# A change to a kernel

A Trainium2 kernel in Tile for eight cores. Each change is traced through the code before it is run; then its result is given, and at the end why.

## The inputs

From the reference program:

~~~python
D_MODEL = 1024
BATCH = 1
SEQ = 512
DEPTH = 1
N_META = 16
RET_HEADS = 4
RET_QK_HEAD = 128
RET_V_HEAD = 256
RET_CHUNK = 128
ROPE_BASE = 10000.0
HY_WIDTH = D_MODEL
HY_SHORT_CONV = 3
HY_EMB_DIM = 33
HY_FILTER_ORDER = 64
HY_FAST_DECAY_PCT = 0.3
HY_SLOW_DECAY_PCT = 1.5
HY_DECAY_TARGET = 1e-2
N_EXPERTS = 16
EC_CAPACITY = 2
D_FF_EXPERT = 2 * D_MODEL
RMS_EPS = 1e-6
RET_QK_W = RET_HEADS * RET_QK_HEAD
RET_V_W = RET_HEADS * RET_V_HEAD
IN_SPLITS = (RET_QK_W, RET_QK_W, RET_V_W, RET_V_W, 3 * HY_WIDTH, D_MODEL, D_MODEL)
IN_PROJ_W = sum(IN_SPLITS)
kernel_name = 'hybrid_retention_hyena_ecmoe_encoder'
~~~

The reference program's inputs, by name, type and shape, before any split over the cores:

~~~text
x: bfloat16 [1, 512, 1024]
meta_tokens: bfloat16 [16, 1024]
norm1_g: bfloat16 [1, 1024]
w_in: bfloat16 [1, 1024, 8192]
ret_decay_fwd: bfloat16 [1, 4]
ret_decay_bwd: bfloat16 [1, 4]
ret_head_norm_g: bfloat16 [1, 1024]
w_ret_out: bfloat16 [1, 1024, 1024]
hy_conv_w: bfloat16 [1, 3, 3072]
hy_conv_b: bfloat16 [1, 3072]
hy_filt_w1: bfloat16 [1, 33, 64]
hy_filt_b1: bfloat16 [1, 64]
hy_filt_w2: bfloat16 [1, 64, 64]
hy_filt_b2: bfloat16 [1, 64]
hy_filt_w3: bfloat16 [1, 64, 64]
hy_filt_b3: bfloat16 [1, 64]
hy_filt_freq: bfloat16 [1, 64]
hy_filt_w4: bfloat16 [1, 64, 2048]
hy_skip: bfloat16 [1, 1024]
w_hy_out: bfloat16 [1, 1024, 1024]
w_o: bfloat16 [1, 1024, 1024]
norm2_g: bfloat16 [1, 1024]
w_router: bfloat16 [1, 1024, 16]
w_exp_gate: bfloat16 [1, 16, 1024, 2048]
w_exp_up: bfloat16 [1, 16, 1024, 2048]
w_exp_down: bfloat16 [1, 16, 2048, 1024]
final_norm_g: bfloat16 [1024]
~~~

## The kernel

This version passes the check below. Parts that the changes do not touch are left out, as marked.

~~~python
import contextlib
import math
import ml_dtypes
import numpy as np
import concourse.bass as bass
import concourse.tile as tile
from concourse import mybir
T = 528
D = 1024
NE = 16
CAP = 66
FF = 2048
NCORE = 8
EPS = 1e-6
BF = mybir.dt.bfloat16
F16 = mybir.dt.float16
F32 = mybir.dt.float32
ALU = mybir.AluOpType
ACTF = mybir.ActivationFunctionType
AX = mybir.AxisListType
C8 = ("core_a", "core_b", "hbm")
K_D = 0
K_CA = 5
K_SA = 10
K_CAN = 15
K_TOK = 20
K_INV = 25
K_MB = 30
K_MBV = 31
K_ID = 32
K_SEL = K_ID + 128
K_FE = K_SEL + 66
K_SGN = K_FE + 66
K_WS = K_SGN + 1
K_WB = K_WS + 5
K_EPS = K_WB + 5
NCF = K_EPS + 1
NW1 = 5
NW2 = 9
MAGIC = 12582912.0
TWO_PI = 2.0 * math.pi
class Placed:
    def __init__(self, pool, order=(), base=0):
        self.pool, self.at, self.end = pool, {}, base
        for name, size in order:
            self.place(name, size)
    def place(self, key, size):
        self.at[key] = self.end
        self.end += (size + 31) // 32 * 32
    def tile(self, shape, dt, name, tag=None, bufs=1):
        key = tag or name
        size = int(np.prod(shape[1:])) * (4 if dt == F32 else 2)
        if key not in self.at:
            self.place(key, ((size + 31) // 32 * 32) * bufs)
        kw = dict(tag=tag) if tag else {}
        return self.pool.tile(list(shape), dt, name=name, bufs=bufs, offset=self.at[key], **kw)
def input_shard_spec():
    return {
        "w_hy_out": (None, None, C8),
        "w_o": (None, None, C8),
        "hy_skip": (None, C8),
        "w_router": (None, C8, None),
        "final_norm_g": (C8,),
        "w_exp_gate": (None, C8, None, None),
        "w_exp_up": (None, C8, None, None),
        "w_exp_down": (None, C8, None, None),
    }
def _tables():
    p = np.arange(128)
    t = np.arange(T, dtype=np.float64)
    tn = t / (T - 1)
    fr = np.linspace(1e-4, 15, 16)
    a2 = (2 * np.pi * t / T)[:, None] * fr[None, :]
    feat = np.concatenate([tn[:, None], np.cos(a2), -np.sin(a2)], -1).T
    cf = np.zeros((NCORE, 128, NCF), np.float32)
    for r in range(NCORE):
        for j in range(5):
            n = 128 * j + p
            th = np.pi * (2 * n + 1) / 1056
            sc = -2.0 / 1056 * (n < T)
            cf[r, :, K_CA + j] = np.cos(th / 2) * sc
            cf[r, :, K_SA + j] = np.sin(th / 2) * sc
            cf[r, :, K_CAN + j] = -np.cos(th / 2) * sc
            tok = 16 + n if j < 4 else p
            cf[r, :, K_TOK + j] = tok
            cf[r, :, K_D + j] = (r % 2) * 264.0
            if j == 4:
                cf[r, :, K_INV + j] = np.where(p < 16, 0.0, 10000.0)
        cf[r, :, K_MB] = math.log(128.0 ** -0.5)
        cf[r, :, K_MBV] = np.where(p < 16, math.log(128.0 ** -0.5), -30000.0)
        cf[r, :, K_ID:K_ID + 128] = np.eye(128)
        for i in range(50):
            cf[r, i, K_SEL + 16 + i] = 1.0
        for i in range(16):
            cf[r, (66 if r == 0 else 50) + i, K_SEL + i] = 1.0
        cf[r, :, K_SGN] = 1.0 - 2.0 * (p % 2)
        cf[r, 0:33, K_FE:K_FE + 66] = feat[:, 66 * r:66 * r + 66]
    inv = 10000.0 ** (-np.arange(64) / 64.0)
    ang = inv[:, None] * t[None, :]
    cos, sin = np.cos(ang), np.sin(ang)
    mx, mn = math.log(1e-2) / 0.3, math.log(1e-2) / 1.5
    deltas = np.abs(np.linspace(mn, mx, D))
    for r in range(NCORE):
        for j in range(5):
            n = 128 * j + p
            ok = n < T
            tt = np.where(ok, n / (T - 1), 0.0)
            cf[r, :, K_WS + j] = -tt * (deltas[1] - deltas[0])
            cf[r, :, K_WB + j] = np.where(ok, -tt * deltas[128 * r], -30000.0)
    cf[:, :, K_EPS] = EPS
    ch = np.concatenate([cos, sin], 1).astype(np.float16)
    k = np.arange(T)
    ph = np.pi * ((np.outer(2 * k + 1, 2 * k + 1)) % 4224) / 2112
    dft = (-np.cos(ph)).astype(np.float16)
    dft0 = np.ascontiguousarray(dft[:512].reshape(4, 128, T).transpose(1, 0, 2))
    dft1 = np.ascontiguousarray(dft[512:])
    return cf, ch, dft0, dft1
def kernel(tc: tile.TileContext, ins: dict, outs: list) -> None:
    nc = tc.nc
    G = [list(range(8))]
    pid = nc.partition_id()
    half = pid % 2
    head = pid // 2
    cf_np, ch_np, dft0_np, dft1_np = _tables()
    cf_d = nc.inline_tensor(cf_np, name="cfd")
    ch_d = nc.inline_tensor(ch_np, name="chd")
    dft0_d = nc.inline_tensor(dft0_np, name="dftd0")
    dft1_d = nc.inline_tensor(dft1_np, name="dftd1")
    V, S, P, TE = nc.vector, nc.scalar, nc.gpsimd, nc.tensor
    sync_dep = mybir.DependencyInfo(mybir.DependencyClass.Sync, mybir.DependencyReason.DATA)
    ET = mybir.EngineType
    with contextlib.ExitStack() as es:
# ... lines 133 to 135 left out
        def big(name="big", bufs=3):
            return ps.tile([128, 2, 512], F32, tag="big", bufs=bufs, name=name)
        def flat(t):
            return t[:].rearrange("p a b -> p (a b)")
        def small(shape=(128, 512), dt=F32, name="small"):
            return ps.tile(list(shape), dt, tag="small", bufs=2, name=name)
        def warm(n, k=512, wmat=None, pw_=None):
            if pw_ is None:
                pw_ = small(name="warm")
            if wmat is None:
                wmat = wo[:].rearrange("p c f -> p (c f)")
            for _ in range(n):
                TE.matmul(pw_[:, 0:k], wmat[:, 0:128], wmat[:, 0:k], start=True, stop=True)
        def rsqrt(out, in_):
            S.activation(out, in_, ACTF.Ln)
            S.activation(out, out, ACTF.Exp, scale=-0.5)
        LNEXP, SILU = "natural_log_exp_and_others", "silu_and_others"
        evXF = sb.tile([128, 8, 8, 66], F16, name="evXF")
# ... lines 154 to 156 left out
        evHD = sb.tile([64, 640], F16, name="evHD")
        evHDv = evHD[:, 0:T].rearrange("p (r f) -> p r f", r=8)
        evA = sb.tile([128, 8, 528], F16, name="evA")
        evAh = evA[:].rearrange("p r f -> p (r f)")[:, 0:8 * 264].rearrange("p (r f) -> p r f", r=8)
        evBH = sb.tile([128, 8, 640], F16, name="evBH")
        evB = evBH[:, :, 0:528]
        evH = evBH[:].bitcast(BF)
        evH4 = sb.tile([128, 8, 128], BF, name="evH4")
        P.memset(evH4[:], 0.0)
        evM = sb.tile([128, 8, 528], F16, name="evM")
        evP = sb.tile([128, 8, 85], F32, name="evP")
        evG = sb.tile([CAP, 8, 4], F32, name="evG")
        evY0 = sb.tile([CAP, 8, 128], BF, name="evY0")
        evY1 = sb.tile([CAP, 8, 128], BF, name="evY1")
        area = es.enter_context(tc.sbuf_pool(name="area", bufs=1))
# ... lines 172 to 176 left out
        ea = Placed(area, (
            ("hx", 2048), ("xn", 2048), ("wu1", 2048), ("wkk", 2048), ("wq", 2048),
            ("hTq", 4224), ("wu2", 2048), ("wv", 4096), ("ch", 2112), ("win", 1280), ("wu0", 2048), ("mk", 5280),
            ("v", 2560), ("PT", 2640), ("kT", 1056), ("qT", 528), ("sg", 2112), ("osq", 1056), ("rso", 1056), ("csq", 1056)))
        def allgather(ev, mine, i, pat="R p c f -> S p (R c) f"):
            cc.remote_dma_broadcast_einops(ev, mine, remote_sem=sems[i], repeat=pat,
                                           sizes=dict(p=16, q=8) if "q" in pat else None)
            cc.wait_inc(sems[i], 16, acquire=[ev])
        S.preload_act_table_set(LNEXP)
        dft = ea.tile([128, 2, 5, 640], F16, name="dft")
        S.dma_start(out=dft[:, 0, 0:2, 0:T], in_=dft0_d[:, 0:2, :])
        hx = ea.tile([82, D], BF, name="hx")
# ... lines 189 to 192 left out
        cf = sb.tile([128, NCF], F32, name="cf")
        nc.sync.dma_start(out=cf[:], in_=cf_d[bass.ds(pid, 1), :, :].rearrange("a p f -> (a p) f"))
        prm0 = ea.tile([32, 128], BF, name="prm0")
        V.memset(prm0[:], 0.0)
        prm = ea.tile([32, 128], BF, name="prm")
        V.memset(prm[:], 0.0)
        S.dma_start(out=prm0[0:8, :], in_=ins["norm1_g"][0].rearrange("(c p) -> c p", p=128))
        mlp = ea.tile([64, 192], BF, name="mlp")
        mlpb = ea.tile([64, 4], BF, name="mlpb")
        mk = ea.tile([128, 5, 264], F32, name="mk")
        mk2 = ea.tile([128, 5, 264], F32, name="mk2", tag="xn2")
        P.iota(mk[:, 0:4, :], pattern=[[-128, 4], [1, 264]], base=-16, channel_multiplier=-1, allow_small_or_imprecise_dtypes=True)
        P.iota(mk[:, 4, :], pattern=[[1, 264]], base=0, channel_multiplier=-1, allow_small_or_imprecise_dtypes=True)
        dec = ea.tile([128, 2], BF, name="dec")
        P.dma_start(out=dec[:, 0:1], in_=ins["ret_decay_fwd"][0:1, bass.ds(head, 1)].to_broadcast([128, 1]))
        P.dma_start(out=dec[:, 1:2], in_=ins["ret_decay_bwd"][0:1, bass.ds(head, 1)].to_broadcast([128, 1]))
        dcol = ea.tile([128, 128], F32, name="dcol")
        P.iota(dcol[:], pattern=[[1, 128]], base=0, channel_multiplier=0, allow_small_or_imprecise_dtypes=True)
        P.dma_start(out=mlp[0:33, 0:64], in_=ins["hy_filt_w1"][0])
        for i, n in ((0, "hy_filt_b1"), (3, "hy_filt_freq")):
# ... lines 213 to 215 left out
        def wdma(out, in_, depth=5):
            d = nc.sync.dma_start(out=out, in_=in_)
            if len(hist) >= depth:
                tc.add_manual_dep(d.ins, hist[-depth].ins.name, sync_dep, reason="pace")
            while after:
                tc.add_manual_dep(d.ins, after.pop().ins.name, sync_dep, reason="exchange first")
            hist.append(d)
        holds = {}
        after = []
        def hold(i, hh):
            if (i, hh) in holds:
                after.append(holds[i, hh])
        def wload(name, off, n):
            t = ea.tile([128, 8, n], BF, name=name)
            wdma(t[:], win_t[:, :, off])
            return t
        wu = [None] * 3
        wu[1] = wload("wu1", bass.ds(pid * 128 + 4096, 128), 128)
        wkk = wload("wkk", bass.ds(head * 128 + 512, 128), 128)
        wdma(dft[:, 0, 2:4, 0:T], dft0_d[:, 2:4, :])
        nc.sync.dma_start(out=mlp[:, 64:128], in_=ins["hy_filt_w2"][0])
        nc.sync.dma_start(out=mlp[:, 128:192], in_=ins["hy_filt_w3"][0])
        for i, n in ((1, "hy_filt_b2"), (2, "hy_filt_b3")):
            nc.sync.dma_start(out=mlpb[:, i:i + 1], in_=ins[n][0].rearrange("(p o) -> p o", o=1))
        st = ea.tile([82, 4], F32, name="st")
        xn = ea.tile([82, D], F16, name="xn")
        S.activation(xn[:, 0:560], hx[:, 0:560], ACTF.Square, accum_out=st[:, 0:1])
        V.scalar_tensor_tensor(xn[:, 560:D], hx[:, 560:D], 1.0, hx[:, 560:D], ALU.mult, ALU.mult, accum_out=st[:, 3:4])
        V.tensor_tensor(st[:, 1:2], st[:, 0:1], st[:, 3:4], ALU.add)
        S.activation(st[:, 2:3], st[:, 1:2], ACTF.Ln, scale=1.0 / D, bias=cf[0:82, K_EPS:K_EPS + 1])
        S.activation(st[:, 2:3], st[:, 2:3], ACTF.Exp, scale=-0.5)
        id16 = ea.tile([128, 128], F16, name="id16")
        V.tensor_copy(id16[:], cf[:, K_ID:K_ID + 128])
        idb = ea.tile([32, 32], BF, name="idb")
        V.tensor_copy(idb[:], cf[0:32, K_ID:K_ID + 32])
        sel = ea.tile([82, 66], F16, name="sel")
        V.tensor_copy(sel[:], cf[0:82, K_SEL:K_SEL + 66])
        win = ea.tile([128, 640], F16, name="win")
        for j in range(5):
            S.activation(win[:, 128 * j:128 * j + 128], dcol[:], ACTF.Exp, scale=cf[:, K_WS + j:K_WS + j + 1],
                         bias=cf[:, K_WB + j:K_WB + j + 1])
        pp = small([128, 1024], BF, name="pp")
        TE.transpose(pp[:, 0:32], prm0[:], idb[:])
        V.tensor_scalar(xn[:], hx[:], st[:, 2:3], None, ALU.mult)
        pf = sb.tile([128, 40], F32, name="pf")
        V.tensor_copy(pf[:, 0:8], pp[:, 0:8])
        hxT = ea.tile([128, 8, 66], F16, name="hxT")
        for hh in range(2):
            px = small(name="pxT")
            for c in range(4):
                TE.matmul(px[:, 66 * c:66 * c + 66], xn[:, 128 * (4 * hh + c):128 * (4 * hh + c) + 128], sel[:], start=True, stop=True)
            hx_op = V.tensor_tensor(hxT[:, 4 * hh:4 * hh + 4, :], px[:, 0:264].rearrange("p (c f) -> p c f", c=4),
                            pf[:, 4 * hh:4 * hh + 4].unsqueeze(2).to_broadcast([128, 4, 66]), ALU.mult)
        allgather(evXF[:], hxT[:], 0, "R p c f -> S p c R f")
        V.memset(evHD[:, T:640], 0.0)
        ones1 = sb.tile([1, 128], BF, name="ones1")
        V.memset(ones1[:], 1.0)
        ones_b = sb.tile([128, 128], BF, name="ones_b")
        V.memset(ones_b[:], 1.0 / 256)
        wg = wload("wg", bass.ds(head * 256 + 2048, 256), 256)
        tc.add_manual_dep(hist[-1].ins, hx_op.ins.name, sync_dep, reason="exchange first")
        nc.sync.dma_start(out=prm[8:17, :],
                          in_=ins["hy_conv_w"][0].rearrange("k (s f) -> (k s) f", s=3)[:, bass.ds(pid * 128, 128)])
        nc.sync.dma_start(out=prm[17:20, :], in_=ins["hy_conv_b"][0].rearrange("(s f) -> s f", s=3)[:, bass.ds(pid * 128, 128)])
        P.dma_start(out=prm[20:21, :], in_=ins["hy_skip"][:, :])
        P.dma_start(out=prm[21:22, :], in_=ins["norm2_g"][0:1, bass.ds(pid * 128, 128)])
        nc.sync.dma_start(out=prm[22:30, :], in_=ins["norm2_g"][0].rearrange("(c p) -> c p", p=128))
        retg = ea.tile([128, 2], BF, name="retg")
        P.dma_start(out=retg[:], in_=ins["ret_head_norm_g"][0, bass.ds(head * 256, 256)].rearrange("(p o) -> p o", o=2))
        w4 = ea.tile([64, 2, 128], BF, name="w4")
        wdma(w4[:], ins["hy_filt_w4"][0].rearrange("k (i f) -> k i f", i=2)[:, :, bass.ds(pid * 128, 128)])
        wq = wload("wq", bass.ds(head * 128, 128), 128)
        ch = ea.tile([128, 1056], F16, name="ch")
        wdma(ch[0:64, :], ch_d[:, :])
        wu[2] = wload("wu2", bass.ds(pid * 128 + 5120, 128), 128)
        wv = wload("wv", bass.ds(head * 256 + 1024, 256), 256)
        wu[0] = wload("wu0", bass.ds(pid * 128 + 3072, 128), 128)
        cosk, sink = ch[:, 0:T], ch[:, T:2 * T]
        P.tensor_copy(ch[64:128, 0:T], ch[0:64, 0:T])
        P.tensor_scalar(ch[64:128, T:2 * T], ch[0:64, T:2 * T], -1.0, None, ALU.mult)
        P.memset(dft[:, :, 0:4, T:640], 0.0)
        V.memset(dft[:, :, 4, :], 0.0)
        wdma(dft[0:16, 0, 4, 0:T], dft1_d[:, :])
        wro = ea.tile([128, 2, D], BF, name="wro", tag="wg")
        wdma(wro[:], ins["w_ret_out"][0, bass.ds(head * 256, 256), :].rearrange("(p s) f -> p s f", s=2))
        wga = wload("wga", bass.ds(pid * 128 + 6144, 128), 128)
        wgb = wload("wgb", bass.ds(pid * 128 + 7168, 128), 128)
        who = sb.tile([128, 8, 128], BF, name="who")
        wdma(who[:], ins["w_hy_out"][0].rearrange("(p c) f -> p c f", p=128))
        xo = sb.tile([128, 5, 128], BF, name="xo")
        V.memset(xo[:, 4, :], 0.0)
        wdma(xo[:, 0:4, :], xin.rearrange("(j p) f -> p j f", p=128)[:, :, bass.ds(pid * 128, 128)])
        P.dma_start(out=xo[0:16, 4, :], in_=ins["meta_tokens"][:, bass.ds(pid * 128, 128)])
        wo = sb.tile([128, 8, 128], BF, name="wo")
        wdma(wo[:], ins["w_o"][0].rearrange("(p c) f -> p c f", p=128))
        wrb = sb.tile([128, NE], BF, name="wrb")
        P.dma_start(out=wrb[:], in_=ins["w_router"][0])
        gfb = sb.tile([128, 128], BF, name="gfb")
        gfr = sb.tile([1, 128], BF, name="gfr")
        P.dma_start(out=gfr[:], in_=ins["final_norm_g"].rearrange("(o f) -> o f", o=1))
# ... lines 316 to 323 left out
        def wpiece(i, pool):
            e, f4, m = pieces[i]
            sh = [128, 8, 512] if m < 2 else [128, 4, 1024]
            t = area.tile(sh, BF, name="wa%d" % i, offset=8192 * pool) if isinstance(pool, int) else \
                pool.tile(sh, BF, tag="w", name="w")
# ... lines 329 to 347 left out
        lgt = ea.tile([128, 8], F32, name="lgt")
# ... lines 349 to 353 left out
        mlpf = ea.tile([64, 196], F32, name="mlpf")
# ... lines 355 to 360 left out
        def win_cols(j):
            return slice(16 + 128 * j, 144 + 128 * j) if j < 4 else slice(0, 128)
        def proj(w, wsel=slice(0, 128)):
            f = flat(big("pj"))
            for a, b in ((0, 512), (512, T)):
                for c in range(8):
                    TE.matmul(f[:, a:b], w[:, c, wsel], hT[:, c, a:b], start=(c == 0), stop=(c == 7))
            return f
        S.preload_act_table_set(SILU)
        hd = cf[0:33, K_FE:K_FE + 66]
        hd3 = ea.tile([64, 1, 66], F16, name="hd3")
        def layer(l, hd):
            kdim = 64 if l else 33
            pm = small(name="pm")
            TE.matmul(pm[0:64, 0:66], mlpf[0:kdim, 64 * l:64 * l + 64], hd, start=True, stop=True)
            va = ea.tile([64, 66], F32, tag="mlpv", name="va", bufs=2)
            vn = ea.tile([64, 66], F32, tag="mlpn", name="vn", bufs=2)
            V.tensor_scalar(va[:], pm[0:64, 0:66], mlpf[:, 192 + l:193 + l], mlpf[:, 195:196], ALU.add, ALU.mult)
            V.tensor_scalar(vn[:], va[:], 1.0 / TWO_PI, MAGIC, ALU.mult, ALU.add)
            V.tensor_scalar(vn[:], vn[:], MAGIC, -TWO_PI, ALU.subtract, ALU.mult)
            V.tensor_tensor(va[:], va[:], vn[:], ALU.add)
            V.tensor_scalar(va[:], va[:], 3.1415925, -3.1415925, ALU.min, ALU.max)
            if l == 2:
                S.activation(hd3[:, 0, :], va[:], ACTF.Sin)
                return None
            hdt = ea.tile([64, 66], F32, tag="mlph", name="hdt", bufs=2)
            S.activation(hdt[:], va[:], ACTF.Sin)
            return hdt[:]
# ... lines 389 to 392 left out
        hTq = ea.tile([128, 8, 264], F16, name="hTq")
# ... lines 394 to 396 left out
        hd2 = layer(1, hd1)
        pp2 = small([128, 1024], BF, name="pp2")
        TE.transpose(pp2[:, 0:32], prm[:], idb[:])
        V.tensor_copy(pf[:, 8:32], pp2[:, 8:32])
# ... lines 401 to 404 left out
        uct = ea.tile([128, 3, T], F16, name="uct")
        uc = [uct[:, s, :] for s in range(3)]
        def conv(s, f):
            S.activation(uc[s], f[:, 0:T], ACTF.Identity, bias=pf[:, 17 + s:18 + s], scale=pf[:, 11 + s:12 + s])
            conv_side(s, f)
        def conv_side(s, f):
            V.scalar_tensor_tensor(uc[s][:, 1:T], f[:, 0:T - 1], pf[:, 8 + s:9 + s], uc[s][:, 1:T], ALU.mult, ALU.add)
            V.scalar_tensor_tensor(uc[s][:, 0:T - 1], f[:, 1:T], pf[:, 14 + s:15 + s], uc[s][:, 0:T - 1], ALU.mult, ALU.add)
        sg = ea.tile([128, 2, 264], F32, name="sg")
        pg = big("pg")
        wg_s = wg[:].rearrange("p c (f s) -> p c s f", s=2)
        for s in range(2):
            for c in range(8):
                TE.matmul(pg[:, s, 0:264], wg_s[:, c, s, :], hTq[:, c, :], start=(c == 0), stop=(c == 7))
        S.activation(uc[1], f1[:, 0:T], ACTF.Identity, bias=pf[:, 18:19], scale=pf[:, 12:13])
        S.activation(sg[:], pg[:, :, 0:264], ACTF.Silu)
        layer(2, hd2)
        allgather(evHDv, hd3[:], 1)
        conv_side(1, f1)
        S.preload_act_table_set(LNEXP)
        csq = ea.tile([128, 2, 264], F16, name="csq")
        V.tensor_copy(csq[:, 0, :], cosk[:, bass.ds(half * 264, 264)])
        V.tensor_copy(csq[:, 1, :], sink[:, bass.ds(half * 264, 264)])
        hw = ea.tile([128, 5, 2, 128], F16, name="hw")
        hpm = ea.tile([128, 5, 2, 128], F16, name="hpm")
        def filt(j):
            pm = flat(big("pw"))
            TE.matmul(pm[:, 0:256], evHD[:, 128 * j:128 * j + 128], w4[:].rearrange("p a b -> p (a b)"), start=True, stop=True)
            V.tensor_tensor(hw[:, j, :, :], pm[:, 0:256].rearrange("p (a b) -> p a b", a=2),
                            win[:, 128 * j:128 * j + 128].unsqueeze(1).to_broadcast([128, 2, 128]), ALU.mult)
        kT = ea.tile([128, T], F16, name="kT")
        qT = ea.tile([128, 264], F16, name="qT")
        rt = ea.tile([128, 4, T], F16, name="rt", tag="xn2")
        def rotate(dst, f, n, cos_, sin_, slot):
            t1 = rt[:, slot, :]
            t2 = rt[:, slot + 1, :]
            V.tensor_tensor(t1[:, 0:n], f[:, 0:n], cos_(slice(0, 128)), ALU.mult)
            V.tensor_tensor(t2[0:64, 0:n], f[64:128, 0:n], sin_(slice(64, 128)), ALU.mult)
            V.tensor_tensor(t2[64:128, 0:n], f[0:64, 0:n], sin_(slice(0, 64)), ALU.mult)
            V.tensor_tensor(dst, t1[:, 0:n], t2[:, 0:n], ALU.add)
        fk = proj(wkk)
        pq = big("pq")
        for c in range(8):
            TE.matmul(pq[:, 0, 0:264], wq[:, c, :], hTq[:, c, :], start=(c == 0), stop=(c == 7))
        rotate(kT[:], fk, T, lambda p: cosk[p, :], lambda p: sink[p, :], 0)
        f2 = proj(wu[2])
        rotate(qT[:], flat(pq), 264, lambda p: csq[p, 0, :], lambda p: csq[p, 1, :], 2)
        conv(2, f2)
        S.activation(mk[:, 0:4, :], mk[:, 0:4, :], ACTF.Exp, bias=cf[:, K_MB:K_MB + 1])
        S.activation(mk[:, 4, :], mk[:, 4, :], ACTF.Exp, bias=cf[:, K_MBV:K_MBV + 1])
        z = ea.tile([128, 640], F16, name="z")
        P.memset(z[:, T:640], 0.0)
        V.tensor_tensor(z[:, 0:T], uc[1], uc[2], ALU.mult)
        for j in range(5):
            m = slice(0, 128) if j < 4 else slice(0, 16)
            P.tensor_scalar(dft[m, 1, j, 0:T], dft[m, 0, j, 0:T][:, ::-1],
                            cf[m, K_SGN:K_SGN + 1], None, ALU.mult)
        v = ea.tile([128, 5, 256], F16, name="v")
        for j in range(5):
            pv_ = small(name="pv_")
            for c in range(8):
                TE.matmul(pv_[:, 0:256], hT[:, c, win_cols(j)], wv[:, c, :], start=(c == 0), stop=(c == 7))
            S.copy(v[:, j, :], pv_[:, 0:256])
            filt(j)
        PT = ea.tile([128, 5, 264], F16, name="PT")
        def scores(j):
            pS = small(name="pS")
            TE.matmul(pS[:, 0:264], kT[:, win_cols(j)], qT[:], start=True, stop=True)
            V.tensor_tensor(PT[:, j, :], pS[:, 0:264], mk[:, j, :], ALU.mult)
        scores(0)
        scores(1)
        f0 = proj(wu[0])
        scores(2)
        pz = small([128, 1024], F16, name="pz")
        for j in range(5):
            TE.transpose(pz[:, 128 * j:128 * j + 128], z[:, 128 * j:128 * j + 128], id16[:])
        zT = ea.tile([128, 640], F16, name="zT")
        S.copy(zT[:], pz[:, 0:640])
        scores(3)
        scores(4)
        V.memset(hw[0:1, 0, 1, :], 0.0)
        V.tensor_tensor(hpm[:, :, 0, :], hw[:, :, 0, :], hw[:, :, 1, :], ALU.add)
        V.tensor_tensor(hpm[:, :, 1, :], hw[:, :, 0, :], hw[:, :, 1, :], ALU.subtract)
        for s in range(2):
            V.tensor_scalar(sg[:, s, :], sg[:, s, :], pf[:, 32 + s:33 + s], None, ALU.mult)
        Gs = ea.tile([128, 2, 5, 128], F16, name="Gs")
        Zs = ea.tile([128, 2, 5, 128], F16, name="Zs")
        def zspec(w):
            f = flat(big("zf"))
            for kt in range(5):
                for j in range(5):
                    TE.matmul(f[:, 128 * kt:128 * kt + 128], dft[:, w, j, 128 * kt:128 * kt + 128],
                              zT[:, 128 * j:128 * j + 128], start=(j == 0), stop=(j == 4))
            S.copy(Zs[:, w, :, :], f[:, 0:640].rearrange("p (a b) -> p a b", a=5))
# ... lines 499 to 503 left out
        osq = ea.tile([128, 2, 264], BF, name="osq")
        S.activation(osq[:], po[:, :, 0:264], ACTF.Square)
        V.tensor_tensor(sg[:], po[:, :, 0:264], sg[:], ALU.mult)
        zspec(0)
        pn = small(name="pn")
        for s in range(2):
            TE.matmul(pn[:, 0:264], ones_b[:], osq[:, s, :], start=(s == 0), stop=(s == 1))
        rso = ea.tile([128, 264], F32, name="rso")
        V.tensor_scalar(rso[:], pn[:, 0:264], EPS, None, ALU.add)
        rsqrt(rso[:], rso[:])
        At = ea.tile([128, 1, T], F16, name="At", tag="hxT")
        for s in range(2):
            V.tensor_tensor(At[:, 0, 264 * s:264 * s + 264], sg[:, s, :], rso[:], ALU.mult)
        def spectrum(kt):
            pc = small(name="pc")
            for w in range(2):
                for j in range(5):
                    TE.matmul(pc[:, 256 * w:256 * w + 256], dft[:, w, j, 128 * kt:128 * kt + 128],
                              hpm[:, j, :, :].rearrange("p a b -> p (a b)"), start=(j == 0), stop=(j == 4))
            t1 = ea.tile([128, 2, 128], F32, tag="gt", name="t1", bufs=2)
            S.activation(t1[:, 0, :], pc[:, 0:128], ACTF.Identity, scale=cf[:, K_CA + kt:K_CA + kt + 1])
            S.activation(t1[:, 1, :], pc[:, 128:256], ACTF.Identity, scale=cf[:, K_SA + kt:K_SA + kt + 1])
            V.scalar_tensor_tensor(Gs[:, 0, kt, :], pc[:, 256:384], cf[:, K_SA + kt:K_SA + kt + 1], t1[:, 0, :], ALU.mult, ALU.add)
            V.scalar_tensor_tensor(Gs[:, 1, kt, :], pc[:, 384:512], cf[:, K_CAN + kt:K_CAN + kt + 1], t1[:, 1, :], ALU.mult, ALU.add)
        Y = ea.tile([128, 2, 5, 128], F16, name="Y")
        tm = ea.tile([128, 4, 5, 128], F16, name="tm")
        zspec(1)
        Ap = ea.tile([128, 8, 264], F16, name="Ap", tag="xn2")
        def retention_out(g):
            pap = big("pap")
            for i in range(2):
                n = 2 * g + i
                for s2 in range(2):
                    TE.matmul(pap[:, i, 0:264], wro[:, s2, 128 * n:128 * n + 128], At[:, 0, 264 * s2:264 * s2 + 264],
                              start=(s2 == 0), stop=(s2 == 1))
            S.copy(Ap[:, 2 * g:2 * g + 2, :], pap[:, :, 0:264])
        for kt in range(5):
            spectrum(kt)
            if kt:
                retention_out(kt - 1)
            if kt in (2, 4):
                a, b = (0, 3) if kt == 2 else (3, 5)
                V.tensor_tensor(tm[:, 0, a:b], Zs[:, 0, a:b], Gs[:, 0, a:b], ALU.mult)
                V.tensor_tensor(tm[:, 1, a:b], Zs[:, 0, a:b], Gs[:, 1, a:b], ALU.mult)
                V.tensor_tensor(tm[:, 2, a:b], Zs[:, 1, a:b], Gs[:, 1, a:b], ALU.mult)
                V.tensor_tensor(tm[:, 3, a:b], Zs[:, 1, a:b], Gs[:, 0, a:b], ALU.mult)
                V.tensor_tensor(Y[:, 0, a:b], tm[:, 0, a:b], tm[:, 2, a:b], ALU.add)
                V.tensor_tensor(Y[:, 1, a:b], tm[:, 3, a:b], tm[:, 1, a:b], ALU.subtract)
        conv(0, f0)
        ga = sb.tile([128, 2, T], F16, name="ga")
        S.preload_act_table_set(SILU)
        f = proj(wga)
        S.activation(ga[:, 0, :], f[:, 0:T], ACTF.Tanh, scale=0.5)
        cc.remote_dma_broadcast_einops(evAh, Ap[:], remote_sem=sems[2], rearrange="R p S d -> S p R d")
        cc.wait_inc(sems[2], 16, acquire=[evAh])
        Bt = sb.tile([128, 1, T], F16, name="Bt", tag="bf")
        bt = ea.tile([128, T], F16, name="bt")
        HV = ((0, 272), (272, T))
        for i, (a, b) in enumerate(HV):
            py = big("py")
            for w in range(2):
                for kt in range(5):
                    TE.matmul(py[:, 0, 0:b - a], Y[:, w, kt, :], dft[:, w, kt, a:b], start=(w == 0 and kt == 0), stop=(w == 1 and kt == 4))
            V.scalar_tensor_tensor(bt[:, a:b], z[:, a:b], pf[:, 20:21], py[:, 0, 0:b - a], ALU.mult, ALU.add)
            holds[7, 3] = V.tensor_tensor(Bt[:, 0, a:b], bt[:, a:b], uc[0][:, a:b], ALU.mult)
            allgather(evB[:, :, a:b], Bt[:, 0, a:b], (3, 12)[i], "R (p q) f -> S (R p) q f")
        f = proj(wgb)
        S.activation(ga[:, 1, :], f[:, 0:T], ACTF.Tanh, scale=0.5)
        S.preload_act_table_set(LNEXP)
        ra = Placed(area, base=NW2 * 8192)
        la = Placed(area, base=NW2 * 8192)
        idx_b = sb.tile([128, 128], BF, name="idx_b")
        V.tensor_copy(idx_b[:], cf[:, K_ID:K_ID + 128])
        m1f = ra.tile([128, T], F32, name="m1")
        as_ = ra.tile([128, 2, T], F32, name="as_")
        hv = evAh.rearrange("p (h s) f -> p h (s f)", h=4)
        for i in range(2):
            V.tensor_tensor(as_[:, i, :], hv[:, 2 * i, :], hv[:, 2 * i + 1, :], ALU.add)
        V.tensor_tensor(as_[:, 0, :], as_[:, 0, :], as_[:, 1, :], ALU.add)
        V.scalar_tensor_tensor(m1f[:], ga[:, 0, :], 1.0, as_[:, 0, :], ALU.add, ALU.mult)
        Mt = sb.tile([128, 1, T], F16, name="Mt")
        m2 = ra.tile([128, T], F32, name="m2", tag="m2")
        for i, (a, b) in enumerate(HV):
            pb = small(name="pb")
            for c in range(8):
                TE.matmul(pb[:, 0:b - a], who[:, c, :], evB[:, c, a:b], start=(c == 0), stop=(c == 7))
            V.scalar_tensor_tensor(m2[:, a:b], ga[:, 1, a:b], 1.0, pb[:, 0:b - a], ALU.add, ALU.mult)
            holds[8, 1] = V.scalar_tensor_tensor(Mt[:, 0, a:b], m2[:, a:b], 4.0, m1f[:, a:b], ALU.mult, ALU.add)
            allgather(evM[:, :, a:b], Mt[:, 0, a:b], (4, 13)[i], "R (p q) f -> S (R p) q f")
        for i in range(NW1, 24):
            k = (i - NW1) % (NW1 + NW2)
            wpiece(i, wp if k >= NW2 else k)
        tokr = ra.tile([128, T], F32, name="tokr")
        P.iota(tokr[:, 0:512], pattern=[[1, 512]], base=16, channel_multiplier=0, allow_small_or_imprecise_dtypes=True)
        P.iota(tokr[:, 512:T], pattern=[[1, 16]], base=0, channel_multiplier=0, allow_small_or_imprecise_dtypes=True)
        i66 = ra.tile([128, CAP], F32, name="i66")
        P.iota(i66[:], pattern=[[1, CAP]], base=0, channel_multiplier=0, allow_small_or_imprecise_dtypes=True)
        tri = ra.tile([128, 128], F32, name="tri")
        V.tensor_scalar(tri[:], tokr[:, 0:128], cf[:, K_TOK:K_TOK + 1], 1e-37, ALU.is_gt, ALU.mult)
        tx = sb.tile([CAP, 512], F16, name="tx")
        V.tensor_copy(tx[:], tokr[0:CAP, 0:512])
        wr = ra.tile([128, NE], F32, name="wr")
        V.tensor_scalar(wr[:], wrb[:], pf[:, 21:22], None, ALU.mult)
        one_b = ra.tile([128, 1], BF, name="one_b")
        V.memset(one_b[:], 1.0)
        C = ra.tile([128, 2, 5, T], BF, name="C")
        P.memset(C[:, :, 4, :], 0.0)
        part = sb.tile([128, 1, 85], F32, name="part")
        P.memset(part[:], 0.0)
        tg = sb.tile([128, 5, 2, 2], F16, name="tg")
        for e in range(2):
            P.tensor_copy(tg[:, :, e, 0], cf[:, K_TOK:K_TOK + 5])
        pxo = small([128, 1024], BF, name="pxo")
        for j in range(5):
            TE.transpose(pxo[:, 128 * j:128 * j + 128], xo[:, j, :], idx_b[:])
        xoT = ra.tile([128, T], BF, name="xoT")
# ... lines 620 to 623 left out
        h2T = ra.tile([128, T], F32, name="h2T", tag="m2")
        sqT = ra.tile([128, T], BF, name="sqT", tag="sqT")
        pl = small(name="pl")
        pht = [big("pht0"), big("pht1")]
        TC = (slice(0, 128), slice(128, 256), slice(272, 400), slice(400, T), slice(256, 272))
# ... lines 629 to 645 left out
        h2 = sb.tile([128, 5, 128], F32, name="h2")
        h2b = sb.tile([128, 1, 640], BF, name="h2b")
        def h2_tile(j):
            ph = big("ph")
            for c in range(8):
                TE.matmul(ph[:, 0, 0:128], evM[:, c, win_cols(j)], wo[:, c, :], start=(c == 0), stop=(c == 7))
            V.scalar_tensor_tensor(h2[:, j, :], ph[:, 0, 0:128], 8.0, xo[:, j, :], ALU.mult, ALU.add)
# ... lines 653 to 655 left out
        rs = sb.tile([128, 5], F32, name="rs")
        V.tensor_reduce(rs[:, 0:4], evPt[:, 0:4], AX.X, ALU.add)
        V.tensor_reduce(rs[:, 4:5], evPt[:, 84:85], AX.X, ALU.add)
        S.activation(rs[:], rs[:], ACTF.Ln, scale=1.0 / D, bias=cf[:, K_EPS:K_EPS + 1])
        S.activation(rs[:], rs[:], ACTF.Exp, scale=-0.5)
        lg = ra.tile([128, 80], F32, name="lg")
        V.tensor_reduce(lg[:], evPt[:, 4:84], AX.X, ALU.add)
        h2_tile(4)
        warm(13)
        l3 = lg[:].rearrange("p (j e) -> p j e", j=5)
        sm = ra.tile([128, 3, 5], F32, name="sm")
        V.tensor_reduce(sm[:, 0, :], l3, AX.X, ALU.max)
        V.tensor_tensor(l3, l3, sm[:, 0, :].unsqueeze(2).to_broadcast([128, 5, NE]), ALU.subtract)
        V.tensor_tensor(l3, l3, rs[:].unsqueeze(2).to_broadcast([128, 5, NE]), ALU.mult)
        def norm2(j):
            S.activation(h2b[:, 0, 128 * j:128 * j + 128], h2[:, j, :], ACTF.Identity, scale=rs[:, j:j + 1])
        for j in range(3):
            norm2(j)
# ... lines 674 to 677 left out
        allgather(evH4[0:16], h2b[0:16, :, 512:640], 14)
        V.tensor_reduce(sm[:, 1, :], l3, AX.X, ALU.add)
        V.reciprocal(sm[:, 2, :], sm[:, 1, :])
        ao = sb.tile([128, 2, 5], F32, name="ao")
        V.tensor_tensor(ao[:], l3[:, :, bass.ds(pid * 2, 2)].rearrange("p j e -> p e j"),
                        sm[:, 2, :].unsqueeze(1).to_broadcast([128, 2, 5]), ALU.mult)
        abc = ra.tile([128, 2, T], F32, name="abc")
        P01 = sb.tile([128, 2, 5, CAP], BF, name="P01")
        rk = ra.tile([128, 2, 5], F32, name="rk")
        for e in range(2):
            pabf = flat(big("pab"))
            for j in (4, 0, 1, 2, 3):
                o, n = (256 + 128 * j, 128) if j < 4 else (240, 16)
                TE.matmul(pabf[:, o:o + n], ao[:, e, j:j + 1].to_broadcast([128, 128]),
                          cf[:, K_ID:K_ID + n], start=True, stop=True)
            if e == 0:
                V.tensor_copy(abc[:, e, 0:272], pabf[:, 240:512])
            else:
                S.copy(abc[:, e, 0:272], pabf[:, 240:512])
            S.copy(abc[:, e, 272:T], pabf[:, 512:768])
        S.preload_act_table_set(SILU)
        warm(5)
        def compare(e):
            for j in (4, 0, 1, 2, 3):
                m, a, b = (slice(0, 128), 16 + 128 * j, 144 + 128 * j) if j < 4 else (slice(0, 16), 0, 16)
                if a:
                    V.tensor_scalar(C[m, e, j, 0:a], abc[m, e, 0:a], ao[m, e, j:j + 1], None, ALU.is_lt)
                V.scalar_tensor_tensor(C[m, e, j, a:b], abc[m, e, a:b], ao[m, e, j:j + 1], tri[m, 0:b - a],
                                       ALU.subtract, ALU.is_lt)
                if b < T:
                    V.tensor_scalar(C[m, e, j, b:T], abc[m, e, b:T], ao[m, e, j:j + 1], None, ALU.is_le)
        def rank(e, nwarm=0):
            pr = small(name="pr")
            for jj, j in enumerate((4, 0, 1, 2, 3)):
                for i in range(5):
                    TE.matmul(pr[:, i:i + 1], C[:, e, j, win_cols(i)], one_b[:], start=(jj == 0 and i == 0),
                              stop=(jj == 4 and i == 4))
                if nwarm:
                    warm(nwarm)
            V.tensor_tensor(rk[:, e, :], pr[:, 0:5], cf[:, K_INV:K_INV + 5], ALU.add)
            V.tensor_tensor(P01[:, e], i66[:].unsqueeze(1).to_broadcast([128, 5, CAP]),
                            rk[:, e, :].unsqueeze(2).to_broadcast([128, 5, CAP]), ALU.is_equal)
        xe = sb.tile([128, 2, 8, CAP], BF, name="xe")
        def gather(e):
            for hh in range(2):
                px = small(name="px")
                for c in range(4):
                    for j in range(5):
                        TE.matmul(px[:, CAP * c:CAP * c + CAP], (evH[:, 4 * hh + c, 128 * j:128 * j + 128] if j < 4 else evH4[:, 4 * hh + c, :]), P01[:, e, j, :],
                                  start=(j == 0), stop=(j == 4))
                V.tensor_tensor(xe[:, e, 4 * hh:4 * hh + 4, :], px[:, 0:264].rearrange("p (c f) -> p c f", c=4),
                                pf[:, 22 + 4 * hh:26 + 4 * hh].unsqueeze(2).to_broadcast([128, 4, CAP]), ALU.mult)
# ... lines 730 to 733 left out
        idg = sb.tile([CAP, 1, 4], F32, name="idg")
        def index():
            pi = small(name="pi")
            V.tensor_copy(tg[:, :, :, 1].rearrange("p j e -> p e j"), ao[:])
            for e in range(2):
                for j in range(5):
                    TE.matmul(pi[0:CAP, 2 * e:2 * e + 2], P01[:, e, j, :], tg[:, j, e, :], start=(j == 0), stop=(j == 4))
            V.tensor_copy(idg[:, 0, :], pi[0:CAP, 0:4])
            allgather(evG[:], idg[:], 7)
# ... lines 743 to 745 left out
        def gate_up(e, f4):
            hid = hids[e]
            pgu = big("pgu")
            for m in range(2):
                w = wgu[e, f4, m]
                for f in range(4):
                    for c in range(8):
                        TE.matmul(pgu[:, m, CAP * f:CAP * f + CAP], w[:, c, 128 * f:128 * f + 128], xe[:, e, c, :],
                                  start=(c == 0), stop=(c == 7))
            sl = sls[f4 % 2]
            S.activation(sl, pgu[:, 0, 0:264], ACTF.Silu)
            V.tensor_tensor(hid[:, 4 * f4:4 * f4 + 4, :].rearrange("p a b -> p (a b)"), sl, pgu[:, 1, 0:264], ALU.mult)
# ... lines 758 to 764 left out
        PgT = la.tile([CAP, 16, 512], BF, name="PgT")
        def onehot(i):
            r, e = divmod(i, 2)
            V.tensor_scalar(PgT[:, i, :], tx[:], evG[:, r, 2 * e:2 * e + 1], evG[:, r, 2 * e + 1:2 * e + 2],
                            ALU.is_equal, ALU.mult)
        h3 = la.tile([128, 4, 128], F32, name="h3")
        def combine(e, ev, pacc, j):
            for r in range(8):
                TE.matmul(pacc, PgT[:, 2 * r + e, 128 * j:128 * j + 128], ev[:, r, :], start=(e == 0 and r == 0), stop=(r == 7))
        for e in range(2):
# ... lines 775 to 780 left out
            ye = la.tile([CAP, 8, 128], BF, name="ye%d" % e)
            if e == 0:
# ... lines 783 to 792 left out
                yT = la.tile([128, 8, CAP], BF, name="yT")
                V.tensor_copy(yT[:, 0:4, :].rearrange("p a b -> p (a b)"), pye[:, 0, 0:264])
                S.copy(yT[:, 4:8, :].rearrange("p a b -> p (a b)"), pye[:, 1, 0:264])
                gate_up(1, 0)
                ptr = small([128, 1024], BF, name="ptr")
                for n in range(8):
                    TE.transpose(ptr[0:CAP, 128 * n:128 * n + 128], yT[:, n, :], idx_b[:])
                V.tensor_copy(ye[:].rearrange("p a b -> p (a b)"), ptr[0:CAP, :])
                for i in range(16):
                    onehot(i)
            else:
                pye = big("pye")
                for f4 in range(3):
                    for f in range(4):
                        for n in range(8):
                            TE.matmul(pye[:, n // 4, CAP * (n % 4):CAP * (n % 4) + CAP], wdn[e, f4][:, f, 128 * n:128 * n + 128],
                                      hid[:, 4 * f4 + f, :], start=(f4 == 0 and f == 0 and n % 4 == 0), stop=(f4 == 2 and f == 3 and n % 4 == 3))
                        if f4 == 2:
                            warm(1)
                    if f4 == 0:
                        for j in range(4):
                            pacc = small(name="pacc")
                            combine(0, evY0, pacc[:, 0:128], j)
                            V.tensor_tensor(h3[:, j, :], pacc[:, 0:128], h2[:, j, :], ALU.add)
                yT = la.tile([128, 8, CAP], BF, name="yT1")
                V.tensor_copy(yT[:, 0:4, :].rearrange("p a b -> p (a b)"), pye[:, 0, 0:264])
                S.copy(yT[:, 4:8, :].rearrange("p a b -> p (a b)"), pye[:, 1, 0:264])
                pyn = [big("pyn0"), big("pyn1")]
                outs_ = ((pyn[0][0:CAP, 0, :], 0, 512), (pyn[1][0:CAP, 0, 0:256], 512, 768), (pyn[1][0:CAP, 1, 0:256], 768, 1024))
                for f in range(4):
                    for o, a, b in outs_:
                        TE.matmul(o, hid[:, 12 + f, :], wdn[e, 3][:, f, a:b], start=(f == 0), stop=(f == 3))
                    if f == 1:
                        for n in range(8):
                            o, a, b = outs_[0 if n < 4 else 1 if n < 6 else 2]
                            TE.matmul(o[:, 128 * n - a:128 * n + 128 - a], yT[:, n, :], idx_b[:], start=False, stop=False)
                yf = ye[:].rearrange("p a b -> p (a b)")
                S.copy(yf[:, 0:512], outs_[0][0])
                V.tensor_copy(yf[:, 512:768], outs_[1][0])
                S.copy(yf[:, 768:1024], outs_[2][0])
            ev = (evY0, evY1)[e]
            cc.remote_dma_broadcast_einops(ev[:], ye[:], remote_sem=sems[8 + e], rearrange="R p S d -> S p R d")
            cc.wait_inc(sems[8 + e], 16, acquire=[ev[:]])
        pacc = []
        for j in range(4):
            pacc.append((small(name="pacc")[:, 0:128] if j % 2 == 0 else big("pacc")[:, 0, 0:128]))
            TE.matmul(pacc[j], cf[:, K_ID:K_ID + 128], h3[:, j, :], start=True, stop=False)
        warm(4, pw_=big("warm")[:, 0, :])
        fin = sb.tile([128, 4, 130], BF, name="fin", tag="bf")
        junk4 = la.tile([128, 128], F32, name="junk4")
        fs = la.tile([128, 4, 4], F32, name="fs")
# ... lines 844 to 860 left out
~~~

## The check

Each version is built for the chip and then run in the instruction-level simulator with its race detector on. The run must end, and the outputs must be finite and agree with the reference within bounds. A version can fail by a data race, a semaphore race, a deadlock, NaN or inf, wrong values, a read of memory that it has not written, or a refusal by the build. The simulator fills memory that was never written with NaN and refuses most reads of bytes that still belong to an earlier tile. Tile gives a tile its slot at its first write; tiles of one tag take their slots in the order in which the code first writes them, while other ready work may be reordered; a deadlock over slots is found when the kernel is built.

## Change 1, to the kernel above

~~~diff
--- before.py
+++ after.py
@@ -34,7 +34,8 @@
 K_WS = K_SGN + 1
 K_WB = K_WS + 5
 K_EPS = K_WB + 5
-NCF = K_EPS + 1
+K_ODD = K_EPS + 1
+NCF = K_ODD + 2
 NW1 = 5
 NW2 = 9
 MAGIC = 12582912.0
@@ -86,6 +87,8 @@
             cf[r, :, K_D + j] = (r % 2) * 264.0
             if j == 4:
                 cf[r, :, K_INV + j] = np.where(p < 16, 0.0, 10000.0)
+        for i in range(2):
+            cf[r, :, K_ODD + i] = 2 * (128 * (2 + i) + p) + 1
         cf[r, :, K_MB] = math.log(128.0 ** -0.5)
         cf[r, :, K_MBV] = np.where(p < 16, math.log(128.0 ** -0.5), -30000.0)
         cf[r, :, K_ID:K_ID + 128] = np.eye(128)
@@ -112,7 +115,7 @@
     k = np.arange(T)
     ph = np.pi * ((np.outer(2 * k + 1, 2 * k + 1)) % 4224) / 2112
     dft = (-np.cos(ph)).astype(np.float16)
-    dft0 = np.ascontiguousarray(dft[:512].reshape(4, 128, T).transpose(1, 0, 2))
+    dft0 = np.ascontiguousarray(dft[:256].reshape(2, 128, T).transpose(1, 0, 2))
     dft1 = np.ascontiguousarray(dft[512:])
     return cf, ch, dft0, dft1
 def kernel(tc: tile.TileContext, ins: dict, outs: list) -> None:
@@ -232,7 +235,6 @@
         wu = [None] * 3
         wu[1] = wload("wu1", bass.ds(pid * 128 + 4096, 128), 128)
         wkk = wload("wkk", bass.ds(head * 128 + 512, 128), 128)
-        wdma(dft[:, 0, 2:4, 0:T], dft0_d[:, 2:4, :])
         nc.sync.dma_start(out=mlp[:, 64:128], in_=ins["hy_filt_w2"][0])
         nc.sync.dma_start(out=mlp[:, 128:192], in_=ins["hy_filt_w3"][0])
         for i, n in ((1, "hy_filt_b2"), (2, "hy_filt_b3")):
@@ -266,6 +268,8 @@
                 TE.matmul(px[:, 66 * c:66 * c + 66], xn[:, 128 * (4 * hh + c):128 * (4 * hh + c) + 128], sel[:], start=True, stop=True)
             hx_op = V.tensor_tensor(hxT[:, 4 * hh:4 * hh + 4, :], px[:, 0:264].rearrange("p (c f) -> p c f", c=4),
                             pf[:, 4 * hh:4 * hh + 4].unsqueeze(2).to_broadcast([128, 4, 66]), ALU.mult)
+        ang = ea.tile([128, 2, T], F32, name="ang", tag="tm")
+        P.iota(ang[:], pattern=[[0, 2], [2, T]], base=1, channel_multiplier=0, allow_small_or_imprecise_dtypes=True)
         allgather(evXF[:], hxT[:], 0, "R p c f -> S p c R f")
         V.memset(evHD[:, T:640], 0.0)
         ones1 = sb.tile([1, 128], BF, name="ones1")
@@ -282,6 +286,11 @@
         nc.sync.dma_start(out=prm[22:30, :], in_=ins["norm2_g"][0].rearrange("(c p) -> c p", p=128))
         retg = ea.tile([128, 2], BF, name="retg")
         P.dma_start(out=retg[:], in_=ins["ret_head_norm_g"][0, bass.ds(head * 256, 256)].rearrange("(p o) -> p o", o=2))
+        turn = dft[:, 1, 0:4, :].rearrange("p a b -> p (a b)").bitcast(F32)[:, 0:2 * T].rearrange("p (a b) -> p a b", a=2)
+        for i in range(2):
+            P.tensor_scalar(ang[:, i, :], ang[:, i, :], cf[:, K_ODD + i:K_ODD + i + 1], -1056.0, ALU.mult, ALU.add)
+            P.tensor_scalar(turn[:, i, :], ang[:, i, :], 1.0 / 4224, MAGIC, ALU.mult, ALU.add)
+            P.tensor_scalar(turn[:, i, :], turn[:, i, :], -MAGIC, -4224.0, ALU.add, ALU.mult)
         w4 = ea.tile([64, 2, 128], BF, name="w4")
         wdma(w4[:], ins["hy_filt_w4"][0].rearrange("k (i f) -> k i f", i=2)[:, :, bass.ds(pid * 128, 128)])
         wq = wload("wq", bass.ds(head * 128, 128), 128)
@@ -292,7 +301,7 @@
         wu[0] = wload("wu0", bass.ds(pid * 128 + 3072, 128), 128)
         cosk, sink = ch[:, 0:T], ch[:, T:2 * T]
         P.tensor_copy(ch[64:128, 0:T], ch[0:64, 0:T])
-        P.tensor_scalar(ch[64:128, T:2 * T], ch[0:64, T:2 * T], -1.0, None, ALU.mult)
+        P.tensor_scalar(ch[64:128, T:2 * T], ch[0:64, T:2 * T], -1.0, 0.0, ALU.mult, ALU.add)
         P.memset(dft[:, :, 0:4, T:640], 0.0)
         V.memset(dft[:, :, 4, :], 0.0)
         wdma(dft[0:16, 0, 4, 0:T], dft1_d[:, :])
@@ -418,6 +427,8 @@
                 TE.matmul(pg[:, s, 0:264], wg_s[:, c, s, :], hTq[:, c, :], start=(c == 0), stop=(c == 7))
         S.activation(uc[1], f1[:, 0:T], ACTF.Identity, bias=pf[:, 18:19], scale=pf[:, 12:13])
         S.activation(sg[:], pg[:, :, 0:264], ACTF.Silu)
+        V.tensor_tensor(ang[:], ang[:], turn, ALU.add)
+        S.activation(dft[:, 0, 2:4, 0:T], ang[:], ACTF.Sin, scale=TWO_PI / 4224 * (1.0 - 1e-7))
         layer(2, hd2)
         allgather(evHDv, hd3[:], 1)
         conv_side(1, f1)
@@ -458,7 +469,7 @@
         for j in range(5):
             m = slice(0, 128) if j < 4 else slice(0, 16)
             P.tensor_scalar(dft[m, 1, j, 0:T], dft[m, 0, j, 0:T][:, ::-1],
-                            cf[m, K_SGN:K_SGN + 1], None, ALU.mult)
+                            cf[m, K_SGN:K_SGN + 1], 0.0, ALU.mult, ALU.add)
         v = ea.tile([128, 5, 256], F16, name="v")
         for j in range(5):
             pv_ = small(name="pv_")
@@ -526,7 +537,7 @@
             V.scalar_tensor_tensor(Gs[:, 0, kt, :], pc[:, 256:384], cf[:, K_SA + kt:K_SA + kt + 1], t1[:, 0, :], ALU.mult, ALU.add)
             V.scalar_tensor_tensor(Gs[:, 1, kt, :], pc[:, 384:512], cf[:, K_CAN + kt:K_CAN + kt + 1], t1[:, 1, :], ALU.mult, ALU.add)
         Y = ea.tile([128, 2, 5, 128], F16, name="Y")
-        tm = ea.tile([128, 4, 5, 128], F16, name="tm")
+        tm = ea.tile([128, 4, 5, 128], F16, name="tm", tag="tm")
         zspec(1)
         Ap = ea.tile([128, 8, 264], F16, name="Ap", tag="xn2")
         def retention_out(g):
@@ -588,7 +599,7 @@
             for c in range(8):
                 TE.matmul(pb[:, 0:b - a], who[:, c, :], evB[:, c, a:b], start=(c == 0), stop=(c == 7))
             V.scalar_tensor_tensor(m2[:, a:b], ga[:, 1, a:b], 1.0, pb[:, 0:b - a], ALU.add, ALU.mult)
-            holds[8, 1] = V.scalar_tensor_tensor(Mt[:, 0, a:b], m2[:, a:b], 4.0, m1f[:, a:b], ALU.mult, ALU.add)
+            holds[8, 2] = V.scalar_tensor_tensor(Mt[:, 0, a:b], m2[:, a:b], 4.0, m1f[:, a:b], ALU.mult, ALU.add)
             allgather(evM[:, :, a:b], Mt[:, 0, a:b], (4, 13)[i], "R (p q) f -> S (R p) q f")
         for i in range(NW1, 24):
             k = (i - NW1) % (NW1 + NW2)
@@ -685,16 +696,16 @@
         P01 = sb.tile([128, 2, 5, CAP], BF, name="P01")
         rk = ra.tile([128, 2, 5], F32, name="rk")
         for e in range(2):
-            pabf = flat(big("pab"))
+            pab = [small(name="pab0"), big("pab1")[:, 0, :]]
             for j in (4, 0, 1, 2, 3):
-                o, n = (256 + 128 * j, 128) if j < 4 else (240, 16)
-                TE.matmul(pabf[:, o:o + n], ao[:, e, j:j + 1].to_broadcast([128, 128]),
+                i, o, n = (j // 2, 16 * (j < 2) + 128 * (j % 2), 128) if j < 4 else (0, 0, 16)
+                TE.matmul(pab[i][:, o:o + n], ao[:, e, j:j + 1].to_broadcast([128, 128]),
                           cf[:, K_ID:K_ID + n], start=True, stop=True)
             if e == 0:
-                V.tensor_copy(abc[:, e, 0:272], pabf[:, 240:512])
+                V.tensor_copy(abc[:, e, 0:272], pab[0][:, 0:272])
             else:
-                S.copy(abc[:, e, 0:272], pabf[:, 240:512])
-            S.copy(abc[:, e, 272:T], pabf[:, 512:768])
+                S.copy(abc[:, e, 0:272], pab[0][:, 0:272])
+            S.copy(abc[:, e, 272:T], pab[1][:, 0:256])
         S.preload_act_table_set(SILU)
         warm(5)
         def compare(e):
@@ -817,8 +828,8 @@
                 yT = la.tile([128, 8, CAP], BF, name="yT1")
                 V.tensor_copy(yT[:, 0:4, :].rearrange("p a b -> p (a b)"), pye[:, 0, 0:264])
                 S.copy(yT[:, 4:8, :].rearrange("p a b -> p (a b)"), pye[:, 1, 0:264])
-                pyn = [big("pyn0"), big("pyn1")]
-                outs_ = ((pyn[0][0:CAP, 0, :], 0, 512), (pyn[1][0:CAP, 0, 0:256], 512, 768), (pyn[1][0:CAP, 1, 0:256], 768, 1024))
+                outs_ = ((big("pyn0")[0:CAP, 0, :], 0, 512), (big("pyn1")[0:CAP, 0, 0:256], 512, 768),
+                         (small(name="pyn2")[0:CAP, 0:256], 768, 1024))
                 for f in range(4):
                     for o, a, b in outs_:
                         TE.matmul(o, hid[:, 12 + f, :], wdn[e, 3][:, f, a:b], start=(f == 0), stop=(f == 3))
~~~

### Trace

1. Hunks in order.
 - Constants: `K_ODD` takes two new `cf` columns and `NCF` grows by 2. The table holds `2 * (128 * (2 + i) + p) + 1`.
 - `dft0` shrinks from four row blocks to two, and the `wdma` of `dft[:, 0, 2:4, 0:T]` is removed.
 - New tile `ang` ([128, 2, 528] F32, tag "tm"), filled by a Pool iota.
 - New view `turn`: F32 over `dft[:, 1, 0:4, :]`. Six Pool ops write `ang` and `turn`.
 - Two Pool `tensor_scalar` calls change `None` into `0.0` with `ALU.add`.
 - A Vector add of `turn` into `ang`, and a Sin that writes `dft[:, 0, 2:4, 0:T]`.
 - `tm` gets tag "tm". `holds[8, 1]` becomes `holds[8, 2]`.
 - `pab` is split between a small and a big PSUM tile. The last third of `pyn` moves to a small tile.

2. Constants. `K_ODD = K_EPS + 1` and `NCF = K_ODD + 2`, so the columns are new and collide with nothing. `cf` takes its width from `NCF`, and its single DMA brings them in. For i=0 the odd factors run from 513 (p=0) to 767 (p=127); for i=1 they run from 769 to 1023. These are 2n+1 for n = 256..511, the rows no longer loaded.

3. Removed DMA. Does any other line still read the dropped half of `dft0_d`? The remaining load, `S.dma_start(out=dft[:, 0, 0:2, 0:T], in_=dft0_d[:, 0:2, :])`, reads exactly blocks 0 and 1. `hist` loses one entry, which only moves the pacing; `hist[-1]` after `wg` still names the `wg` load.

4. Formula. The iota gives 2k+1, the same for both i. The first Pool op gives x = (2n+1)(2k+1) - 1056, at most 1023*1055 - 1056 = 1078209, below 2^24 and so exact in fp32. `turn` becomes N = x/4224 rounded by MAGIC, then (N)(-4224). `ang + turn` lies in [-2112, 2112], and the Sin scale maps that to [-pi, pi]. sin(pi*m/2112 - pi/2) = -cos(pi*m/2112), the old entry. The formula is right if `turn` arrives intact.

5. Bytes of `turn`. `dft` is [128, 2, 5, 640] F16, so one j block is 1280 bytes and one w half is 6400. `dft[:, 1, 0:4, :]` covers 5120 contiguous bytes, which is 1280 F32, of which `[:, 0:2 * T]` takes 1056, bytes 0..4223 of half w=1. The rows start on 4-byte boundaries. Flat element i*528 + k holds (i, k).

6. Is anything else written to those bytes between the Pool ops and the read? The Pool ops come just after `retg`. The read, `V.tensor_tensor(ang[:], ang[:], turn, ALU.add)`, comes after the Silu of `sg`. Between them stands `P.memset(dft[:, :, 0:4, T:640], 0.0)`. It covers both w halves.
 For w=1 it zeroes, within each block, bytes 1056..1279:
 - j=0: bytes 1056..1279, F32 elements 264..319.
 - j=1: bytes 2336..2559, elements 584..639.
 - j=2: bytes 3616..3839, elements 904..959.
 - j=3: bytes 4896..5119, beyond `turn`.
 So the memset falls inside `turn` three times. Tile orders accesses by the order of the code: the memset follows the writes of `turn` (both on Pool, on the same tile), and the Vector read follows the memset. The zeros are therefore what the add reads, on every schedule.

7. Effect by element. Elements 264..319 are i=0, k=264..319. Elements 584..639 are i=1, k=56..111. Elements 904..959 are i=1, k=376..431. There `ang` keeps x unreduced. For i=0, p=0, k=264: m = 513*529 = 271377, x = 270321; the Sin argument is 270321*2*pi/4224, about 402 rad. For i=1, p=127, k=431: m = 1023*863 = 882849, x = 881793, about 1312 rad. Elements outside the three windows are correct, for example k=0 of i=0: x = 513 - 1056 = -543, N = 0.

8. Does Sin tolerate such arguments? The Trainium skill's page on activation tables says that inputs at or above a function's high threshold take one saturation cubic instead of a bucket, so periodicity is not provided by the instruction. It gives no threshold for Sin, nor how the simulator evaluates it. `layer` reduces its argument by MAGIC and clamps it to 3.1415925 before its own Sin, which shows the intended domain. If the simulator computed a full-range sine, fp32 rounding near 1300 rad would cost only about 1e-4 and the result would survive.

9. Who uses those entries? `dft[:, 0, 2:4]` feeds `zspec(0)`, `spectrum` and the `py` matmuls; the reversed copy into `dft[m, 1, j, 0:T]` carries the same errors into w=1. The copy overwrites `turn`, but follows its read. With wrong entries in 168 of the 1056 (i, k) columns, the long convolution, the routing scores and the output move materially.

10. Tag "tm". `Placed.place` sizes the key at first use: `ang` is 2*528*4 = 4224 bytes, while `tm` is 4*5*128*2 = 5120. The next key placed is "wg" (not in the preset list), so the last 896 bytes of `tm` lie over the start of "wg", where `wro` lives. `wro` is read through `retention_out(3)`, at kt=4, while `tm` is first written at kt=2. Is that a cycle? The reads of `wro` need `At`, `pap` slots and the copies into `Ap`, none of which needs `tm`; `spectrum(3)` and `spectrum(4)` do not need it either. If the pool makes overlapping placements wait, as `wa%d` over `ea` suggests, `tm` starts late and ready work on other engines goes ahead. The printed lines do not show how explicit offsets are enforced, so this stays a possible fault only.

11. Moved offsets. "wg" and later keys move by +4224 until the old place of `tm`, and the total drops by 896 bytes. `wgb` now passes 73728, where `ra` begins, so `m1f` and `as_` may wait for `proj(wgb)`, which needs neither.

12. The two `0.0`/`add` pairs leave values unchanged apart from the sign of zero. All new Pool operands are in SBUF, which Pool requires.

13. `pab`: j=4 takes columns 0..15, j=0 16..143, j=1 144..271 of the small tile; j=2 and j=3 take 0..255 of the big one. The copies read 272 and 256 columns. Each matmul has `start=True` and `stop=True`, so nothing accumulates across them. Every range fits one bank.

14. `pyn2` is 256 F32 in one small bank. Its first matmul has `start=True` at f=0, and the transposes add at f=1 with flags off, in its own bank. The later `pacc` for j=2 may wait for the copy from `outs_[2]`; that copy does not need `pacc`.

15. `holds[8, 2]`: its consumer is in `wpiece`, partly left out. The held Vector op precedes the weight pieces from `NW1` on in code and needs none of them.

16. Ranking. The certain fault is the zeroing of parts of `turn` by the padding memset: 168 (i, k) columns reach Sin hundreds of radians out of range. The `tm`/`wro` overlap is only possible. The forecast is finite wrong values, with a remaining chance of passing if the simulated Sin is exact over all arguments.

Verdict before the run: it gives wrong values (chance of passing: 13 in 100).

### Result

The version deadlocked.

~~~text
concourse.bass_interp.DeadlockException: Deadlock detected!
Tile wg_211 (needed by I-212, InstDMACopy from kernel.py::220) is waiting for a slot of tag 'offset=68768 bytes=4096 bufs=1 align_bytes=32' of pool 'area' (bufs=1); live tiles on the bytes of that tag's free slots: ang_202.
If tiles on the same bytes must be live at the same time, give one of them other bytes, for example with offset= or a larger ring window.
Core 0, ins I-213, InstDMACopy from kernel.py::281 deadlocked waiting for instruction I-212, InstDMACopy from kernel.py::220 to start in instruction I-213
Core 0, ins I-214, InstDMACopy from kernel.py::283 deadlocked waiting for instruction I-213, InstDMACopy from kernel.py::281 to start in instruction I-214
Core 0, ins I-217, InstDMACopy from kernel.py::286 deadlocked waiting for instruction I-214, InstDMACopy from kernel.py::283 to start in instruction I-217
Core 0, ins I-227, InstDMACopy from kernel.py::220 deadlocked waiting for instruction I-217, InstDMACopy from kernel.py::286 to start in instruction I-227
Core 0, ins I-227, InstDMACopy from kernel.py::220 deadlocked waiting for instruction I-214, InstDMACopy from kernel.py::283 to start in instruction I-227
Core 0, ins I-229, InstDMACopy from kernel.py::220 deadlocked waiting for instruction I-227, InstDMACopy from kernel.py::220 to start in instruction I-229
Core 0, ins I-231, InstDMACopy from kernel.py::220 deadlocked waiting for instruction I-229, InstDMACopy from kernel.py::220 to start in instruction I-231
Core 0, ins I-235, InstDMACopy from kernel.py::220 deadlocked waiting for instruction I-212, InstDMACopy from kernels/tile_own_7
~~~

## Trying a fix

The message, cut at its end, says that `wg_211` waits for `ang_202` on its 4096 bytes at 68768. `Placed.tile` sizes key "tm" from `ang`: 2*528*4 = 4224 bytes, 64544 to 68768. Tiles of one tag share a slot of the largest size, and `tm` needs 4*5*128*2 = 5120. The slot ends at 69664, 896 bytes into "wg". `ang` is last read by the Sin, written after the `pg` matmuls and Silu that need `wg`; what orders the Sin behind them is not shown, likely the activation order. Later DMAs queue behind I-212. The shared tag on `ang` set it off. Reserving 5120 bytes before `ang` keeps the intended sharing. Separately, step 6 is right: the pad memset zeroes parts of `turn`, so it must follow the add.

~~~diff
--- before.py
+++ after.py
@@ -269,4 +269,5 @@
             hx_op = V.tensor_tensor(hxT[:, 4 * hh:4 * hh + 4, :], px[:, 0:264].rearrange("p (c f) -> p c f", c=4),
                             pf[:, 4 * hh:4 * hh + 4].unsqueeze(2).to_broadcast([128, 4, 66]), ALU.mult)
+        ea.place("tm", 5120)
         ang = ea.tile([128, 2, T], F32, name="ang", tag="tm")
         P.iota(ang[:], pattern=[[0, 2], [2, T]], base=1, channel_multiplier=0, allow_small_or_imprecise_dtypes=True)
@@ -303,5 +304,4 @@
         P.tensor_copy(ch[64:128, 0:T], ch[0:64, 0:T])
         P.tensor_scalar(ch[64:128, T:2 * T], ch[0:64, T:2 * T], -1.0, 0.0, ALU.mult, ALU.add)
-        P.memset(dft[:, :, 0:4, T:640], 0.0)
         V.memset(dft[:, :, 4, :], 0.0)
         wdma(dft[0:16, 0, 4, 0:T], dft1_d[:, :])
@@ -429,4 +429,5 @@
         S.activation(sg[:], pg[:, :, 0:264], ACTF.Silu)
         V.tensor_tensor(ang[:], ang[:], turn, ALU.add)
+        P.memset(dft[:, :, 0:4, T:640], 0.0)
         S.activation(dft[:, 0, 2:4, 0:T], ang[:], ACTF.Sin, scale=TWO_PI / 4224 * (1.0 - 1e-7))
         layer(2, hd2)
~~~

"wg" now starts at 69664, where the shared slot ends, and the area total equals the kernel's before the change. The later memset still precedes every reader of the padding and leaves `turn` whole, so Sin arguments stay within pi. The risks are `wgb` now lying past 73728 under `as_`, whose writes follow `proj(wgb)` in the code, and left-out lines. Both look harmless, so a pass is more likely than not. Chance of passing: 80 in 100.

The patched version passed the check.

The build now completes and the check passes, which fits the message: with "wg" clear of the shared slot, its load no longer waits for `ang`. The run was not on a chip. It does not show which order held the Sin back; "likely the activation order" was a guess. It tests no hunk alone, so it does not show what the early memset would have done to the outputs; that it zeroes parts of `turn` rests on the code. The patch gives up the early clearing of the padding and keeps the rest of the change.

## Why change 1 failed

The deciding rule is Tile's: the slots of one tag take the size of the largest tile with that tag, whichever tile comes first, while `Placed.tile` reserves only for its first caller. Before the change `tm` had no tag and its own key, sized from itself, so reservation and slot agreed and no neighbour was covered. Where placed tiles overlap, Tile keeps their first writes in program order, and each waits for the last use of the tiles written earlier on its bytes; so the load of `wg` had to wait for the Sin, the last use of `ang`. The printed lines do not show what in turn held the Sin behind that load.

On a chip. The build stops while the instructions are being ordered, so no program exists and nothing reaches a chip.

The trace in hindsight. Step 10 went wrong. It found the 896 bytes but laid them to `tm` over `wro` late in the kernel, took `ang` to occupy only its own bytes, and left the matter "a possible fault only", so step 16 ranked it below the memset and forecast wrong values. The tag's largest size, applied to `ang`, shows the overlap with `wg` from the start. The next question, what `ang`'s release waits for, was never asked.

Steps 6 and 7 hold by code order: the padding memset zeroes 168 of the 1056 columns of `turn` before the add. Their effect on the outputs was never run, since the build stopped first and the patched version clears the padding only after the add.

Step 11 undercounts. With `wg` ending at 72864, `wga` occupies 73408 to 75456 and crosses 73728 already, while `wgb` lies wholly past it. In the patched version `wga` lies at 74304 to 76352, under `m1f` and `as_`, and the key "wg" itself ends at 73760, so `wro` also reaches 32 bytes into the place of `m1f`; the last reads of both stand earlier in the code than the writes of `m1f` and `as_`.

To carry over. When a placement helper sizes a key from its first tile and a later tile of the same tag is larger, measure the slot by the largest tile, see which neighbouring key it covers, and ask whether the first tile's release waits on that neighbour.
